# A change to a kernel

A Trainium2 kernel in Tile. Each change is traced through the code before it is run; then its result is given, and at the end why.

## The inputs

From the reference program:

~~~python
D_MODEL = 2048
BATCH = 1
SEQ = 512
DEPTH = 1
CHUNK = 64
N_MIXERS = 2
EPS = 1e-6
SSM_EXPAND = 2
D_INNER = SSM_EXPAND * D_MODEL
SSM_HEADDIM = 64
SSM_HEADS = D_INNER // SSM_HEADDIM
SSM_GROUPS = 8
SSM_HEADS_PER_GROUP = SSM_HEADS // SSM_GROUPS
SSM_STATE = 128
SSM_CONV = 4
SSD_CHUNK = CHUNK
CONV_DIM = D_INNER + 2 * SSM_GROUPS * SSM_STATE
SSM_IN = D_INNER + CONV_DIM + SSM_HEADS
DT_MIN = 1e-3
DT_MAX = 1e-1
POOL_EXPAND = 2
D_POOL = POOL_EXPAND * D_MODEL
POOL_WINDOWS = (2, 4, 8, 16)
POOL_GROUPS = len(POOL_WINDOWS)
POOL_GROUP_DIM = D_POOL // POOL_GROUPS
kernel_name = "hybrid_ssd_multiscale_pool_trunk"
_drawn_inputs = setup_inputs
def setup_inputs(seed: int = 0) -> dict:
    key = jax.random.key(seed)
    ks = jax.random.split(key, 20)
    n_a = (DEPTH + N_MIXERS - 1) // N_MIXERS
    n_b = DEPTH // N_MIXERS
    f32 = jnp.float32
    x = jax.random.normal(ks[0], (BATCH, SEQ, D_MODEL), f32)
    ln_g = 1.0 + 0.05 * jax.random.normal(ks[1], (DEPTH, D_MODEL), f32)
    final_g = 1.0 + 0.05 * jax.random.normal(ks[2], (D_MODEL,), f32)
    ssm_w_in = jax.random.normal(ks[3], (n_a, D_MODEL, SSM_IN), f32) * D_MODEL ** -0.5
    ssm_conv_w = jax.random.normal(ks[4], (n_a, SSM_CONV, CONV_DIM), f32) * SSM_CONV ** -0.5
    ssm_conv_b = 0.01 * jax.random.normal(ks[5], (n_a, CONV_DIM), f32)
    u_dt = jax.random.uniform(ks[6], (n_a, SSM_HEADS), f32)
    dt0 = jnp.exp(u_dt * (np.log(DT_MAX) - np.log(DT_MIN)) + np.log(DT_MIN))
    ssm_dt_bias = dt0 + jnp.log(-jnp.expm1(-dt0))
    ssm_a_log = jnp.log(jax.random.uniform(ks[7], (n_a, SSM_HEADS), f32, 1.0, 16.0))
    ssm_d = 1.0 + 0.1 * jax.random.normal(ks[8], (n_a, SSM_HEADS), f32)
    ssm_norm_g = 1.0 + 0.05 * jax.random.normal(ks[9], (n_a, D_INNER), f32)
    ssm_w_out = jax.random.normal(ks[10], (n_a, D_INNER, D_MODEL), f32) * D_INNER ** -0.5
    pool_w_in = jax.random.normal(ks[11], (n_b, D_MODEL, 2 * D_POOL), f32) * D_MODEL ** -0.5
    pool_w_group = jax.random.normal(ks[12], (n_b, POOL_GROUPS, POOL_GROUP_DIM, POOL_GROUP_DIM), f32) * POOL_GROUP_DIM ** -0.5
    pool_scale = 1.0 + 0.1 * jax.random.normal(ks[13], (n_b, D_POOL), f32)
    pool_w_out = jax.random.normal(ks[14], (n_b, D_POOL, D_MODEL), f32) * D_POOL ** -0.5
    return {"x": x, "ln_g": ln_g, "final_g": final_g,
            "ssm_w_in": ssm_w_in, "ssm_conv_w": ssm_conv_w, "ssm_conv_b": ssm_conv_b,
            "ssm_dt_bias": ssm_dt_bias, "ssm_a_log": ssm_a_log, "ssm_d": ssm_d,
            "ssm_norm_g": ssm_norm_g, "ssm_w_out": ssm_w_out,
            "pool_w_in": pool_w_in, "pool_w_group": pool_w_group,
            "pool_scale": pool_scale, "pool_w_out": pool_w_out}
def setup_inputs(seed=0):
    import zlib
    import numpy as np
    out = dict(_drawn_inputs(seed))
    spreads = {}
    factors = {'ssm_conv_b': 5.767}
    for name, (base, spread) in spreads.items():
        noise = np.random.default_rng([zlib.crc32(name.encode()), seed]).standard_normal(out[name].shape)
        drawn = base * np.exp(spread * noise) if base else spread * noise
        out[name] = __import__('jax').numpy.asarray(drawn.astype(out[name].dtype))
    for name, factor in factors.items():
        out[name] = (out[name] * factor).astype(out[name].dtype)
    return out
~~~

## The kernel

This version passes the check below.

~~~python
from contextlib import ExitStack
import numpy as np
import concourse.bass as bass
import concourse.tile as tile
from concourse import mybir
from concourse._compat import with_exitstack
from concourse.masks import make_identity
F32 = mybir.dt.float32
F32R = mybir.dt.float32r
AF = mybir.ActivationFunctionType
ALU = mybir.AluOpType
MANUAL = {mybir.EngineType.PE, mybir.EngineType.SP, mybir.EngineType.Pool}
P = 128
L = 512
DM = 2048
KT = DM // P
DI = 4096
G = 8
H = 64
HD = 64
NC = L // P
UPG = 4
NU = G * UPG
EPS = 1e-6
KH = KT // 2
LH = L // 2
@with_exitstack
def mamba_layer(ctx: ExitStack, tc: tile.TileContext, d: dict, out: bass.AP):
    nc = tc.nc
    V, S, T, Q = nc.vector, nc.scalar, nc.tensor, nc.gpsimd
    sl = slice(None)
    ctx.enter_context(tc.manual_schedule(engines=MANUAL))
    urgent = tc.high_priority
    const = ctx.enter_context(tc.tile_pool(name="const", bufs=1))
    wp = ctx.enter_context(tc.tile_pool(name="wp", bufs=3))
    dram = ctx.enter_context(tc.tile_pool(name="dram", bufs=1, space=bass.MemoryType.DRAM))
    def psum(name, bufs):
        return tc.tile_pool(name=name, bufs=bufs, space=bass.MemoryType.PSUM)
    ps_mm = ctx.enter_context(psum("ps_mm", 2))
    ph1 = ExitStack()
    sp = ph1.enter_context(tc.tile_pool(name="ssd", bufs=1))
    edge = ctx.enter_context(tc.tile_pool(name="edge", bufs=1, side="right"))
    edge.tile([P, 8], F32, name="edge")
    phx = ExitStack()
    xp = phx.enter_context(tc.tile_pool(name="xhat", bufs=1, side="right"))
    ps_q = ph1.enter_context(psum("ps_q", 1))
    ps_s = ph1.enter_context(psum("ps_s", 2))
    ps_tr = ph1.enter_context(psum("ps_tr", 1))
    ps_yd = ph1.enter_context(psum("ps_yd", 1))
    ps_yo = ph1.enter_context(psum("ps_yo", 1))
    lng = const.tile([P, KT], F32, name="lng")
    S.dma_start(lng, d["lng"])
    one = const.tile([P, 1], F32, name="one")
    V.memset(one, 1.0)
    S.activation(one, one, AF.Identity)
    par = const.tile([P, 48 * 5 + 2 * NU], F32, name="par")
    convw = par[:, 0:192].rearrange("p (t k) -> p t k", k=4)
    convb = par[:, 192:240]
    dskip = par[:, 240:240 + NU]
    ng = par[:, 240 + NU:240 + 2 * NU]
    dab = const.tile([P, 2 * H], F32, name="dab")
    dtb, expa = dab[:, 0:H], dab[:, H:2 * H]
    RB = {"ra": 3, "rb": 1, "rc": 2}
    def load_piece(src, shape, name="ra"):
        raw = wp.tile(shape, F32, name=name, bufs=RB[name])
        nc.sync.dma_start(raw, src)
        return raw
    def split_piece(raw, shape, pool, names=("hi", "lo"), bufs=None):
        hi = pool.tile(shape, F32R, name=names[0], bufs=bufs)
        lo = pool.tile(shape, F32R, name=names[1], bufs=bufs)
        S.copy(out=hi, in_=raw)
        V.tensor_tensor(out=lo, in0=raw, in1=hi, op=ALU.subtract)
        return hi, lo
    def rsqrt_small(dst, ssq, pool, n, width, tag, bufs=1):
        v = pool.tile([P, width], F32, name=f"{tag}_v", bufs=bufs)
        V.tensor_scalar(out=v, in0=ssq, scalar1=1.0 / n, scalar2=EPS, op0=ALU.mult, op1=ALU.add)
        r = pool.tile([P, width], F32, name=f"{tag}_r", bufs=bufs)
        S.activation(r, v, AF.Sqrt)
        V.reciprocal(r, r)
        t = pool.tile([P, width], F32, name=f"{tag}_t", bufs=bufs)
        V.tensor_tensor(out=t, in0=r, in1=r, op=ALU.mult)
        V.tensor_tensor(out=t, in0=t, in1=v, op=ALU.mult)
        V.tensor_scalar(out=t, in0=t, scalar1=-0.5, scalar2=1.5, op0=ALU.mult, op1=ALU.add)
        V.tensor_tensor(out=dst, in0=r, in1=t, op=ALU.mult)
    yscr = [dram.tile([P, UPG, L], F32, name=f"yscr{g}") for g in range(G)]
    cscr = dram.tile([H, L], F32, name="cscr")
    escr = dram.tile([H, 2 * P], F32, name="escr")
    NPL = 8
    seq = [(("B", 0), ("C", 0))]
    for u in range(NU):
        if u % UPG == 2 and u + 2 < NU:
            seq.append((("B", u // UPG + 1), ("C", u // UPG + 1)))
        seq.append((("x", u), ("z", u)))
    plain = [s for pair in (seq[0], seq[1], seq[2], seq[3]) for s in pair]
    quads = [pair if pair[0][0] == "B" else pair[::-1] for pair in seq[NPL // 2:]]
    tile_of = {"z": 0, "x": 32, "B": 64, "C": 72}
    QS = 28
    at = {s: i * KT for i, s in enumerate(plain)}
    for i, pair in enumerate(quads):
        for s in pair:
            at[s] = NPL * KT + i * QS
    END = NPL * KT + len(quads) * QS
    WSH = [P, 8, P]
    OSH = [P, 2, L]
    def every(*pairs):
        return [(s, pairs) for s in range(4)]
    blocks = [[(0, (0,))] + every(0, 1)[1:] + [(0, (1, 2))] + every(2)[1:], (2, 3), every(3, 12), (4, 5),
              every(13), every(14, 15)]
    wo_order = [(p, s) for blk in blocks[:-1] if type(blk) is list for s, pairs in blk for p in pairs]
    def n_pieces(blk):
        return sum(len(pairs) for _, pairs in blk) if type(blk) is list else 0
    QSH = [P, 4, LH]
    base = [END]
    for i, blk in enumerate(blocks):
        late = 4 if i == 0 or type(blocks[i - 1]) is tuple else 0
        base.append(base[-1] + (4 * QS if type(blk) is tuple else 8 * n_pieces(blk) + late))
    def wo_src(p, s):
        return d["wo"][p // 2, s, :, p % 2 * 2:p % 2 * 2 + 2, :]
    pieces = {}
    opieces = {}
    rtag = ("ra", "ra", "rb", "rc")
    def w_half(s, half):
        kind, i = s
        return d["wi"][tile_of[kind] + i, :, half * 8:half * 8 + 8, :]
    def get_piece(n):
        if n < 2 * NPL and n not in pieces:
            pieces[n] = split_piece(load_piece(w_half(plain[n // 2], n % 2), WSH, rtag[n % 4]), WSH, wp)
    def get_out(n, name="ra"):
        if n < len(wo_order) and n not in opieces:
            opieces[n] = split_piece(load_piece(wo_src(*wo_order[n]), OSH, name), OSH,
                                     *((op, ("oh", "ol")) if n % 4 == 3 else (wp,)))
    xh = xp.tile([P, KT, L], F32R, name="xh")
    xl = xp.tile([P, KT, L], F32R, name="xl")
    SSH = [P, 4, LH]
    xr = sp.tile([P, L + 48], F32, name="xr")
    def load_x(k2):
        raw = xp.tile([P, 2, L], F32, name=f"s{k2}")
        n = 2 if k2 else 1
        for j in range(0, 2, n):
            nc.sync.dma_start(raw[:, j:j + n, :], d["xT"][:, 2 * k2 + j:2 * k2 + j + n, :])
        return raw
    def split_x(k2, raw):
        for j in range(2):
            k = 2 * k2 + j
            S.activation(xh[:, k, :], raw[:, j, :], AF.Identity, scale=lng[:, k:k + 1])
            V.scalar_tensor_tensor(out=xl[:, k, :], in0=raw[:, j, :], scalar=lng[:, k:k + 1],
                                   in1=xh[:, k, :].bitcast(F32), op0=ALU.mult, op1=ALU.subtract)
    sx = const.tile([P, L], F32, name="sx")
    ssq = const.tile([P, 2 * NC], F32, name="ssq")
    def square_x(i):
        raw = xp.tile([P, DM // 2], F32, name=f"s{8 + i % 4}")
        nc.sync.dma_start(raw, d["x"][i // 2 * P:(i // 2 + 1) * P, (i % 2) * (DM // 2):(i % 2 + 1) * (DM // 2)])
        S.activation(raw, raw, AF.Square, accum_out=ssq[:, i:i + 1])
    def mm_k(ps, w, k8, k):
        hi, lo = w
        for n, (a, b) in enumerate(((hi, xh), (hi, xl), (lo, xh))):
            for c in (slice(0, LH), slice(LH, L)):
                T.matmul(ps[:, c], a[:, k8, :], b[:, k, c], start=k == 0 and n == 0 and c.start == 0,
                         stop=k == KT - 1 and n == 2 and c.stop == L, skip_group_check=True)
    ps_bc = [ps_yo.tile([P, L], F32, name="yo"), ps_yd.tile([P, L], F32, name="yd")]
    w0, raws, xraw, dts = {}, {}, {}, {}
    def bc_raw(t, half):
        raws[t, half] = wp.tile(WSH, F32, name=rtag[2 * half + t], bufs=RB[rtag[2 * half + t]])
        names, bufs = (("h1h", "h1l"), 1) if t and half else (("hi", "lo"), None)
        w0[t, half] = [wp.tile(WSH, F32R, name=n, bufs=bufs) for n in names]
    def bc_load(t, half, c):
        nc.sync.dma_start(raws[t, half][:, c, :], w_half(plain[t], half)[:, c, :])
    def bc_split(t, half, c):
        raw, (hi, lo) = raws[t, half], w0[t, half]
        S.copy(out=hi[:, c, :], in_=raw[:, c, :])
        V.tensor_tensor(out=lo[:, c, :], in0=raw[:, c, :], in1=hi[:, c, :], op=ALU.subtract)
    q0, q1 = slice(0, 4), slice(4, 8)
    for t in range(2):
        bc_raw(t, 0)
    bc_load(0, 0, q0)
    xraw[0] = load_x(0)
    bc_load(1, 0, q0)
    xraw[1] = load_x(1)
    bc_load(0, 0, q1)
    bc_load(1, 0, q1)
    xraw[2] = load_x(2)
    for k in range(KT):
        if k == 0:
            bc_split(0, 0, q0)
            split_x(0, xraw[0])
            bc_split(1, 0, q0)
        elif k % 2 == 0:
            split_x(k // 2, xraw[k // 2])
        if k >= 8:
            square_x(k - 8)
        if k == 2:
            for t in range(2):
                bc_split(t, 0, q1)
            xraw[3] = load_x(3)
        if k == 4:
            for t in range(2):
                bc_raw(t, 1)
                bc_load(t, 1, sl)
                if t == 0:
                    xraw[4] = load_x(4)
            xraw[5] = load_x(5)
        if k == 6:
            for t in range(2):
                bc_split(t, 1, q0)
            xraw[6] = load_x(6)
            xraw[7] = load_x(7)
        if k == 8:
            for t in range(2):
                bc_split(t, 1, q1)
        if k == 10:
            nc.sync.dma_start(par, d["par"])
            get_piece(4)
            wd = xp.tile([P, KT, HD], F32, name="s0")
            nc.sync.dma_start(wd, d["wdt"])
            nc.sync.dma_start(dab, d["dab"].partition_broadcast(P))
        if k == 12:
            get_piece(5)
        for t in range(2):
            mm_k(ps_bc[t], w0[t, k // 8], k % 8, k)
    ident = const.tile([P, P], F32, name="ident")
    make_identity(nc, ident)
    mask = const.tile([P, 3, P], F32, name="mask")
    Q.memset(mask, 1.0)
    for i in (0, 1):
        Q.affine_select(out=mask[:, i, :], in_=mask[:, i, :], compare_op=ALU.is_ge, fill=0.0, base=0,
                        pattern=[[1, P]], channel_multiplier=-1)
    tri = mask[:, 0, :]
    ones = const.tile([P, P], F32, name="ones")
    Q.memset(ones, 1.0)
    Q.memset(xr[:, 0:3], 0.0)
    rtok = const.tile([P, NC], F32, name="rtok")
    rbc = const.tile([P, L], F32, name="rbc")
    def x_norm():
        st4 = const.tile([P, NC], F32, name="st4")
        V.tensor_tensor(out=st4, in0=ssq[:, 0::2], in1=ssq[:, 1::2], op=ALU.add)
        rsqrt_small(rtok, st4, const, DM, NC, "rx")
        diag = sp.tile([P, NC, P], F32, name="z", bufs=2)
        for c in range(NC):
            V.tensor_scalar(out=diag[:, c, :], in0=ident, scalar1=rtok[:, c:c + 1], scalar2=None, op0=ALU.mult)
        def rest():
            prb = ps_tr.tile([P, L], F32, name="tr")
            for c in range(NC):
                T.matmul(prb[:, c * P:(c + 1) * P], ones, diag[:, c, :], start=True, stop=True)
            V.tensor_copy(out=rbc, in_=prb)
        return rest
    dt = const.tile([P, NC, H], F32, name="dt")
    cs = const.tile([P, NC, H], F32, name="cs")
    nwl = const.tile([P, NC, H], F32, name="nwl")
    win = const.tile([P, 2, H], F32, name="win")
    dts["raw"] = wd
    def dt_load():
        wd = dts["raw"]
        wa = [sp.tile([P, KT // 2, P], F32R, name=n) for n in ("csb", "m")]
        for i in range(2):
            c = slice(i * 8, i * 8 + 8)
            S.copy(out=wa[i][:, :, 0:H], in_=wd[:, c, :])
            V.tensor_tensor(out=wa[i][:, :, H:P], in0=wd[:, c, :], in1=wa[i][:, :, 0:H], op=ALU.subtract)
        dts["w"] = wa
    def dt_mm():
        ps = ps_tr.tile([P, L], F32, name="tr")
        for k in range(KT):
            w = dts["w"][k // 8][:, k % 8, :]
            T.matmul(ps, w, xh[:, k, :], start=k == 0, stop=False)
            T.matmul(ps, w, xl[:, k, :], start=False, stop=k == KT - 1)
        dr = sp.tile([P, L], F32, name="sn")
        with urgent():
            V.tensor_tensor(out=dr, in0=ps, in1=rbc, op=ALU.mult)
        dts["r"] = dr
    def dt_softplus():
        pt = ps_tr.tile([P, NC, P], F32, name="tr")
        for c in range(NC):
            T.transpose(pt[:, c, :], dts["r"][:, c * P:(c + 1) * P], ident)
        t0 = sp.tile([P, NC, H], F32, name="z", bufs=2)
        t1 = sp.tile([P, NC, H], F32, name="bt", bufs=2)
        t2 = sp.tile([P, NC, H], F32, name="z", bufs=2)
        with urgent():
            V.tensor_tensor(out=t0, in0=pt[:, :, 0:H], in1=dtb.unsqueeze(1).to_broadcast([P, NC, H]), op=ALU.add)
            V.tensor_tensor(out=t0, in0=pt[:, :, H:P], in1=t0, op=ALU.add)
        V.scalar_tensor_tensor(out=t1, in0=t0, scalar=-1.0, in1=t0, op0=ALU.mult, op1=ALU.max)
        S.activation(t1, t1, AF.Exp, scale=-1.0)
        V.tensor_scalar(out=t2, in0=t1, scalar1=2.0, scalar2=None, op0=ALU.add)
        V.reciprocal(t2, t2)
        V.tensor_tensor(out=t1, in0=t1, in1=t2, op=ALU.mult)
        V.tensor_tensor(out=t2, in0=t1, in1=t1, op=ALU.mult)
        q = sp.tile([P, NC, H], F32, name="bt", bufs=2)
        V.tensor_scalar(out=q, in0=t2, scalar1=1.0 / 17, scalar2=None, op0=ALU.mult)
        for n in (15, 13, 11, 9, 7, 5, 3):
            V.scalar_tensor_tensor(out=q, in0=q, scalar=1.0 / n, in1=t2, op0=ALU.add, op1=ALU.mult)
        V.scalar_tensor_tensor(out=q, in0=q, scalar=1.0, in1=t1, op0=ALU.add, op1=ALU.mult)
        V.tensor_scalar(out=t0, in0=t0, scalar1=0.0, scalar2=None, op0=ALU.max)
        V.scalar_tensor_tensor(out=dt, in0=q, scalar=2.0, in1=t0, op0=ALU.mult, op1=ALU.add)
        S.activation(expa, expa, AF.Exp)
        V.scalar_tensor_tensor(out=t1, in0=dt, scalar=-1.0, in1=expa.unsqueeze(1).to_broadcast([P, NC, H]),
                               op0=ALU.mult, op1=ALU.mult)
        dts["a"] = t1
    def dt_cumul():
        pc = ps_tr.tile([P, NC, H], F32, name="tr")
        T.matmul(pc, tri, dts["a"], start=True, stop=True)
        with urgent():
            V.tensor_copy(out=cs, in_=pc)
    def dt_sums():
        pl = ps_tr.tile([P, NC, H], F32, name="tr")
        T.matmul(pl, ones, dts["a"], start=True, stop=True)
        with urgent():
            V.tensor_tensor(out=nwl, in0=pl, in1=cs, op=ALU.subtract)
            V.tensor_tensor(out=win[:, 0, :], in0=nwl[:, 0, :], in1=pl[:, 1, :], op=ALU.add)
        V.tensor_copy(out=win[:, 1, :], in_=nwl[:, 1, :])
        S.activation(win, win, AF.Exp)
    def dt_spread():
        pct = ps_tr.tile([H, NC, P], F32, name="tr")
        for c in range(NC):
            T.transpose(pct[:, c, :], cs[:, c, :], ident)
        cst = sp.tile([H, NC, P], F32, name="sn")
        with urgent():
            V.tensor_copy(out=cst, in_=pct)
        nc.sync.dma_start(cscr, cst.rearrange("h c l -> h (c l)"))
        ec = sp.tile([H, 2, P], F32, name="m")
        S.activation(ec[:, 0, :], cst[:, 2, :], AF.Exp)
        S.activation(ec[:, 1, :], cst[:, 3, :], AF.Exp, bias=cst[:, 2, P - 1:P])
        nc.sync.dma_start(escr, ec.rearrange("h c l -> h (c l)"))
    def conv_silu(t, name):
        ca = sp.tile([P, L], F32, name=name, bufs=2)
        V.tensor_scalar(out=ca, in0=xr[:, 3:L + 3], scalar1=convw[:, t, 3:4], scalar2=convb[:, t:t + 1],
                        op0=ALU.mult, op1=ALU.add)
        for k in range(3):
            V.scalar_tensor_tensor(out=ca, in0=xr[:, k:k + L], scalar=convw[:, t, k:k + 1], in1=ca,
                                   op0=ALU.mult, op1=ALU.add)
        with urgent():
            S.activation(ca, ca, AF.Silu)
        return ca
    def normed(ps):
        V.tensor_tensor(out=xr[:, 3:L + 3], in0=ps, in1=rbc, op=ALU.mult)
    def split(src, shape, name, bufs=1):
        hi = sp.tile(shape, F32R, name=name + "h", bufs=bufs)
        lo = sp.tile(shape, F32R, name=name + "l", bufs=bufs)
        S.copy(out=hi, in_=src)
        V.tensor_tensor(out=lo, in0=src, in1=hi, op=ALU.subtract)
        return hi, lo
    gr = [dict() for _ in range(G)]
    un = [dict() for _ in range(NU)]
    def g_b(g):
        gr[g]["B"] = conv_silu(32 + g, "bc")
    def g_bt(g):
        pbt = ps_tr.tile([P, 2, P], F32, name="tr")
        for c in range(2):
            T.transpose(pbt[:, c, :], gr[g]["B"][:, c * P:(c + 1) * P], ident)
        Bt = sp.tile([P, 2, P], F32, name="bt", bufs=2)
        with urgent():
            S.copy(out=Bt, in_=pbt)
        gr[g]["Bt"] = Bt
    def g_c(g):
        gr[g]["C"] = conv_silu(40 + g, "bc")
        gr[g]["Cs"] = split(gr[g]["C"][:, LH:L], [P, LH], "cst", 2)
    def g_cb(g, i):
        if i == 0:
            gr[g]["cbm"] = sp.tile([P, 2, 3, P], F32, name="cbm")
        B, C = gr[g]["B"], gr[g]["C"]
        pcb = (ps_yo if i else ps_yd).tile([P, 3, P], F32, name="yo" if i else "yd")
        s0 = slice(i * 2 * P, i * 2 * P + P)
        s1 = slice(i * 2 * P + P, (i + 1) * 2 * P)
        T.matmul(pcb[:, 0::2, :], B[:, s0], C[:, i * 2 * P:(i + 1) * 2 * P], start=True, stop=True)
        T.matmul(pcb[:, 1, :], B[:, s1], C[:, s1], start=True, stop=True)
        with urgent():
            V.tensor_tensor(out=gr[g]["cbm"][:, i], in0=pcb, in1=mask, op=ALU.mult)
    def u_load(u):
        csb = sp.tile([P, 2, L], F32, name="csb")
        nc.sync.dma_start(csb, cscr[2 * u:2 * u + 2, :].partition_broadcast(P))
        ecs = sp.tile([P, 2 * P], F32, name="ecs", bufs=3)
        for hh in range(2):
            nc.sync.dma_start(ecs[hh * HD:hh * HD + HD, :], escr[2 * u + hh, :].partition_broadcast(HD))
        un[u]["csb"], un[u]["ecs"] = csb, ecs
    def u_decay(u):
        csb, h0, cbm = un[u]["csb"], 2 * u, gr[u // UPG]["cbm"]
        m = sp.tile([P, 2, 6, P], F32, name="m")
        for i in range(2):
            for hh in range(2):
                h = h0 + hh
                la = csb[:, hh, i * 2 * P:i * 2 * P + P]
                lb = csb[:, hh, i * 2 * P + P:(i + 1) * 2 * P]
                S.activation(m[:, i, hh, :], la, AF.Relu, scale=-1.0, bias=cs[:, 2 * i, h:h + 1])
                S.activation(m[:, i, 2 + hh, :], lb, AF.Relu, scale=-1.0, bias=cs[:, 2 * i + 1, h:h + 1])
                S.activation(m[:, i, 4 + hh, :], lb, AF.Exp, bias=nwl[:, 2 * i, h:h + 1])
        S.activation(m[:, :, 0:4, :], m[:, :, 0:4, :], AF.Exp, scale=-1.0)
        m6 = m.rearrange("p c (b h) l -> p (c b) h l", h=2)
        V.tensor_tensor(out=m6, in0=m6, op=ALU.mult,
                        in1=cbm.rearrange("p c b l -> p (c b) l").unsqueeze(2).to_broadcast([P, 6, 2, P]))
        un[u]["m"] = m
    def u_x(u):
        un[u]["xs"] = conv_silu(u, "xs")
    def u_xt(u):
        xs, h0 = un[u]["xs"], 2 * u
        pt = ps_tr.tile([P, NC, 2, HD], F32, name="tr")
        for c in range(NC):
            T.transpose(pt[:, c], xs[:, c * P:(c + 1) * P], ident)
        xd = sp.tile([P, NC, 2, HD], F32, name="xd")
        with urgent():
            V.tensor_tensor(out=xd, in0=pt, in1=dt[:, :, h0:h0 + 2].unsqueeze(3).to_broadcast([P, NC, 2, HD]),
                            op=ALU.mult)
        xw = sp.tile([P, 2, 2, HD], F32, name="xw")
        V.tensor_tensor(out=xw, in0=xd[:, 0:2],
                        in1=win[:, :, h0:h0 + 2].unsqueeze(3).to_broadcast([P, 2, 2, HD]), op=ALU.mult)
        un[u]["xd"], un[u]["xw"] = xd, xw
    def u_state(u):
        pyo = ps_yo.tile([P, 3, P], F32, name="yo")
        Bt, xw = gr[u // UPG]["Bt"], un[u]["xw"]
        for c in range(2):
            T.matmul(pyo[:, 2, :], Bt[:, c, :], xw[:, c].rearrange("p h d -> p (h d)"), start=c == 0, stop=c == 1)
        if u == 0:
            sp.tile([P, 16], F32, name="gap")
        with urgent():
            un[u]["sts"] = split(pyo[:, 2, :], [P, P], "sts")
        un[u]["pyo"] = pyo
    def u_yd(u):
        pyd = ps_yd.tile([P, 2, 2 * P], F32, name="yd")
        xs, x, m = un[u]["xs"], un[u]["xd"], un[u]["m"]
        for i in range(2):
            for hh in range(2):
                r = slice(hh * HD, hh * HD + HD)
                T.matmul(pyd[r, i, :], x[:, 2 * i, hh, :], m[:, i, hh::4, :],
                         start=i == 0, stop=False, skip_group_check=True)
            for hh in range(2):
                r = slice(hh * HD, hh * HD + HD)
                T.matmul(pyd[r, i, P:2 * P], x[:, 2 * i + 1, hh, :], m[:, i, 2 + hh, :],
                         start=False, stop=i == 1, skip_group_check=True)
        y = xs
        V.scalar_tensor_tensor(out=y, in0=xs, scalar=dskip[:, u:u + 1], in1=pyd.rearrange("p c l -> p (c l)"),
                               op0=ALU.mult, op1=ALU.add)
        un[u]["y"], un[u]["pyd"] = y, pyd.rearrange("p c l -> p (c l)")
    def u_yo(u):
        y, ecs, z = un[u]["y"], un[u]["ecs"], un[u]["z"]
        pyo = un[u]["pyo"].rearrange("p b l -> p (b l)")[:, 0:2 * P]
        (ah, al), (bh, bl) = un[u]["sts"], gr[u // UPG]["Cs"]
        T.matmul(pyo, ah, bh, start=True, stop=False)
        T.matmul(pyo, ah, bl, start=False, stop=False)
        T.matmul(pyo, al, bh, start=False, stop=True)
        V.tensor_tensor(out=ecs, in0=pyo, in1=ecs, op=ALU.mult)
        V.tensor_tensor(out=y[:, 2 * P:L], in0=y[:, 2 * P:L], in1=ecs, op=ALU.add)
        V.tensor_tensor(out=z, in0=y, in1=z, op=ALU.mult)
        nc.sync.dma_start(yscr[u // UPG][:, u % UPG, :], z)
        if u == 0:
            S.activation(sx, z, AF.Square)
        else:
            y2 = un[u]["pyd"]
            S.activation(y2, z, AF.Square)
            V.tensor_tensor(out=sx, in0=sx, in1=y2, op=ALU.add)
    lo_, hi_ = slice(0, LH), slice(LH, L)
    form = {}
    def x_forms(g, j):
        k = 4 * g + 2 * j
        n1, n2 = [(sp if n in ("csb", "m") else wp).tile([P, 2, L], F32, name=n, bufs=1)
                  for n in (("csb", "m"), ("h1h", "h1l"))[j]]
        for n, k0 in ((n1, k), (n2, KH + k)):
            nc.sync.dma_start(n, d["xT"][:, k0:k0 + 2, :])
            for i in range(2):
                S.activation(n[:, i, :], n[:, i, :], AF.Identity, scale=lng[:, k0 + i:k0 + i + 1])
        if j == 0:
            for f, s in ((1, 0), (2, 4), (4, 8)):
                form[f, g] = [xp.tile(SSH, F32R, name=f"s{s + 2 * g + i}") for i in range(2)]
        jj = slice(2 * j, 2 * j + 2)
        t = wp.tile([P, 2, 2, LH], F32, name="rc", bufs=2)
        t1, t2 = t[:, 0], t[:, 1]
        def put(f, t):
            hi, lo = [x[:, jj, :] for x in form[f, g]]
            S.copy(out=hi, in_=t)
            V.tensor_tensor(out=lo, in0=t, in1=hi, op=ALU.subtract)
        V.tensor_tensor(out=t1, in0=n2[:, :, hi_], in1=n1[:, :, hi_], op=ALU.subtract)
        V.scalar_tensor_tensor(out=t2, in0=t1, scalar=-1.0, in1=n1[:, :, lo_], op0=ALU.mult, op1=ALU.subtract)
        put(1, t1)
        V.scalar_tensor_tensor(out=t1, in0=t2, scalar=-1.0, in1=n2[:, :, lo_], op0=ALU.mult, op1=ALU.subtract)
        put(2, t2)
        put(4, t1)
    def x_form3(j):
        kk = slice(2 * j, 2 * j + 2)
        h, lo = xh[:, kk, hi_], xl[:, kk, hi_]
        t = xr[:, 3:L + 3].rearrange("p (k l) -> p k l", k=2)
        V.tensor_tensor(out=t, in0=xh[:, kk, lo_], in1=h, op=ALU.subtract)
        V.tensor_tensor(out=t, in0=t, in1=xl[:, kk, lo_], op=ALU.add)
        V.tensor_tensor(out=t, in0=t, in1=lo, op=ALU.subtract)
        S.copy(out=h, in_=t)
        V.tensor_tensor(out=lo, in0=t, in1=h, op=ALU.subtract)
    def q_src(n, half, tile_):
        if n < len(quads):
            return w_half(quads[n][tile_], half), WSH
        i, s = divmod(n - len(quads), 4)
        return d["wq"][oquads[i][half], s, tile_], QSH
    def q_split(n, f, own=False):
        raw = qs[n][f]
        with urgent() if n >= len(quads) else ExitStack():
            qs[n, f] = split_piece(raw, WSH if n < len(quads) else QSH, wp, *((("h1h", "h1l"), 1) if own else ()))
    def q_load(n, f, half, tile_, name):
        qs.setdefault(n, {})[f] = load_piece(*q_src(n, half, tile_), name)
    def q_fetch(n, f, old, half, tile_):
        raw = qs[n][old]
        nc.gpsimd.dma_start(raw, q_src(n, half, tile_)[0], accum_op=ALU.add)
        qs[n][f] = raw
    def q_add(n, f, old, other):
        raw = qs[n][old]
        V.tensor_tensor(out=raw, in0=raw, in1=qs[n][other], op=ALU.add)
        qs[n][f] = raw
    qs = {}
    oquads = [blk for blk in blocks if type(blk) is tuple]
    def q_events(n, b, last, e=0, t1=0, lone=False):
        for o, f, a in ((-38 - e, q_load, ("R11", 0, 0, "ra")), (-23 - e, q_split, ("R11", True)),
                        (-23 - e, q_fetch, ("T1", "R11", 0, 1)), (-3 - e // 2 - t1, q_split, ("T1",)),
                        (-12 - e // 2, q_load, ("R22", 1, 1, "rc")), (1 - e // 2, q_add, ("T2", "T1", "R22")),
                        *(((5, q_split, ("R22",)), (9, q_split, ("T2",))) if lone else
                          ((5, q_split, ("T2",)), (9, q_split, ("R22",)))),
                        (-8, q_load, ("R21", 1, 0, "rc")), (12, q_add, ("T4", "T2", "R21")),
                        (13, q_split, ("R21",)),
                        (-7, q_load, ("R12", 0, 1, "rb")), (-7, q_fetch, ("T3", "R12", 1, 1)),
                        (17, q_split, ("T3",)), (23 if last else 29, q_split, ("T4",))):
            add(b + o, f, n, *a)
    def operand(f, k):
        if f in (1, 2, 4):
            return [x[:, k % 4, :] for x in form[f, k // 4]]
        k0, tt = {11: (0, lo_), 3: (0, hi_), 12: (KH, lo_), 22: (KH, hi_)}[f]
        return [x[:, k0 + k, tt] for x in (xh, xl)]
    def product(ps, w, f, first, step):
        for k in range(KH):
            if k % 2 == 0:
                run(step + k // 2)
            hi, lo = w()
            ah, al = operand(f, k)
            T.matmul(ps, hi[:, k, :], ah, start=first and k == 0, stop=False, skip_group_check=True)
            T.matmul(ps, hi[:, k, :], al, start=False, stop=False, skip_group_check=True)
            T.matmul(ps, lo[:, k, :], ah, start=False, stop=k == KH - 1, skip_group_check=True)
    def gate(u, ps, first=False):
        z = sp.tile([P, L], F32, name="z", bufs=2)
        with urgent() if first else ExitStack():
            V.tensor_tensor(out=z, in0=ps, in1=rbc, op=ALU.mult)
        S.activation(z, z, AF.Silu)
        un[u]["z"] = z
    def pair(n, prev):
        b = NPL * KT + n * QS
        (kp, ip), (kq, iq) = quads[n]
        s_, r_ = ps_s.tile([P, L], F32, name="S")[:, lo_], ps_q.tile([P, LH], F32, name="R")
        sn = sp.tile([P, 2, LH], F32, name="sn")
        zq = xr[:, 3:L + 3]
        W = lambda f: lambda: qs[n, f]
        A = ps_mm.tile([P, L], F32, name="mm")
        def first(step):
            product(s_, W("R11"), 11, True, step)
            with urgent():
                S.copy(out=A[:, lo_], in_=s_)
        def second(step):
            product(r_, W("T1"), 1, True, step)
            with urgent():
                S.copy(out=sn[:, 1, :], in_=r_)
        if prev:
            first(b)
            second(b + 4)
            prev(b + 8)
        else:
            second(b)
            first(b + 4)
            for i in range(8, 12):
                run(b + i)
        def third(step):
            product(r_, W("R22"), 4, False, step)
        def fourth(step):
            product(s_, W("T2"), 2, False, step)
            with urgent():
                S.copy(out=sn[:, 0, :], in_=s_)
        for f, step in zip((fourth, third) if prev else (third, fourth), (b + 12, b + 16)):
            f(step)
        with urgent():
            V.tensor_tensor(out=zq[:, lo_], in0=r_, in1=sn[:, 0, :], op=ALU.add)
        product(A[:, lo_], W("R21"), 12, False, b + 20)
        product(s_, W("T3"), 3, False, b + 24)
        with urgent():
            V.tensor_tensor(out=zq[:, hi_], in0=s_, in1=sn[:, 1, :], op=ALU.add)
            S.copy(out=A[:, hi_], in_=s_)
        V.scalar_tensor_tensor(out=zq, in0=zq, scalar=-1.0, in1=rbc, op0=ALU.mult, op1=ALU.mult)
        (g_c if kq == "C" else u_x)(iq)
        def last(step):
            product(A[:, hi_], W("T4"), 22, False, step)
            if kp == "B":
                with urgent():
                    normed(A)
                g_b(ip)
            else:
                gate(ip, A, True)
            qs.pop(n)
        return last
    ev = {}
    def add(step, f, *a):
        ev.setdefault(step, []).append((f, a))
    for g in range(1, G):
        for i in range(2):
            add(at["x", 4 * g] + 34, g_cb, g, i)
        add(at["x", 4 * g] + 34, g_bt, g)
    steps = {0: [66, 71, 63, 75, 87, 92], 1: [56, 65, 50, 68, 86, 92], NU - 1: [36, 46, 44, 65, 65, 71]}
    for u in range(NU):
        w = steps.get(u, [42, 54, 44, 72, 72, 78])
        for f in (3, 4, 5, 0, 2, 1):
            add(at["x", u] + w[f], (u_load, u_decay, u_xt, u_state, u_yd, u_yo)[f], u)
    for n in range(len(quads)):
        q_events(n, NPL * KT + n * QS, n == len(quads) - 1, 0 if n else 14, lone=not n)
    for i in range(4):
        add(49 + 7 * i, x_forms, i // 2, i % 2)
        add(114 + 4 * i, x_form3, i)
    def run(step):
        for f, a in ev.pop(step, ()):
            f(*a)
    def finish(n, ps):
        kind, i = plain[n]
        if kind == "z":
            gate(i, ps)
        else:
            normed(ps)
            {"B": g_b, "C": g_c, "x": u_x}[kind](i)
    def split_y(yr, k, h, lo):
        S.activation(h, yr, AF.Identity, scale=ng[:, k:k + 1])
        V.scalar_tensor_tensor(out=lo, in0=yr, scalar=ng[:, k:k + 1], in1=h.bitcast(F32), op0=ALU.mult,
                               op1=ALU.subtract)
    YB = {0: "h1", 1: "ya", 2: "yb", 3: "ya", 12: "yb", 13: "ya", 14: "yb", 15: "yc"}
    def load_y(p):
        n = YB[p]
        pool = wp if n == "h1" else op if n == "ya" else fp
        early = p in (0, 2)
        yr = (wp if early else op).tile([P, 2, L], F32, name="ra" if early else "yr", bufs=RB["ra"] if early else 2)
        nc.sync.dma_start(yr, yscr[p // 2][:, p % 2 * 2:p % 2 * 2 + 2, :])
        h, lo = [pool.tile([P, 2, L], F32R, name=n + c, bufs=1) for c in "hl"]
        for j in range(2):
            split_y(yr[:, j, :], 2 * p + j, h[:, j, :], lo[:, j, :])
        ys[p] = h, lo
    ys = {}
    add(END - QS + 8, load_y, 0)
    add(END - 9, get_out, 0, "rc")
    add(END - 4, get_out, 1, "rb")
    b0 = 2 * KT
    st = {}
    def norm_a():
        with urgent():
            st["rest"] = x_norm()
    def norm_b():
        with urgent():
            st["rest"]()
        finish(0, ps_bc[0])
        finish(1, ps_bc[1])
        finish(2, st["x0"])
    add(b0 + 3, dt_load)
    add(b0 + 10, norm_a)
    add(b0 + 16, norm_b)
    add(b0 + 18, dt_mm)
    add(b0 + 44, g_bt, 0)
    add(b0 + 26, dt_softplus)
    add(b0 + 37, g_cb, 0, 0)
    add(b0 + 37, g_cb, 0, 1)
    add(b0 + 59, dt_cumul)
    add(b0 + 62, dt_sums)
    add(b0 + 64, dt_spread)
    for n in range(2, NPL):
        ps = None
        for k in range(KT):
            if k % 8 == 0:
                get_piece(2 * n + k // 8 + 2)
            run(n * KT + k)
            if ps is None:
                ps = (ps_mm.tile([P, L], F32, name="mm") if n % 2 == 0 else
                      ps_s.tile([P, L], F32, name="S"))
            mm_k(ps, pieces[2 * n + k // 8], k % 8, k)
            if k % 8 == 7:
                del pieces[2 * n + k // 8]
        if n == 2:
            st["x0"] = ps
        else:
            finish(n, ps)
    prev = None
    for n in range(len(quads)):
        prev = pair(n, prev)
    step = END
    yform = {}
    yraw = {}
    def y_fetch(i, j):
        yraw[i, j] = n1, n2 = [op.tile([P, 2, L], F32, name="yr", bufs=2) for _ in range(2)]
        for n, g in zip((n1, n2), oquads[i]):
            nc.sync.dma_start(n, yscr[g][:, 2 * j:2 * j + 2, :])
            for k in range(2):
                kk = 4 * g + 2 * j + k
                S.activation(n[:, k, :], n[:, k, :], AF.Identity, scale=ng[:, kk:kk + 1])
    def y_forms(i, j):
        n1, n2 = yraw.pop((i, j))
        if j == 0:
            if i == 0:
                op.tile([P, 16], F32, name="gap")
            for f in YF:
                yform[i, f] = [op.tile(QSH, F32R, name=f"f{f}{c}") for c in "hl"]
            if i == 0:
                op.tile([P, 32], F32, name="gap1")
        jj = slice(2 * j, 2 * j + 2)
        t = fp.tile([P, 2, 2, LH], F32, name="yt")
        t1, t2 = t[:, 0], t[:, 1]
        def put(f, t):
            hi, lo = [x[:, jj, :] for x in yform[i, f]]
            S.copy(out=hi, in_=t)
            V.tensor_tensor(out=lo, in0=t, in1=hi, op=ALU.subtract)
        put(11, n1[:, :, lo_])
        V.tensor_tensor(out=t1, in0=n2[:, :, hi_], in1=n1[:, :, hi_], op=ALU.subtract)
        put(1, t1)
        V.scalar_tensor_tensor(out=t2, in0=t1, scalar=-1.0, in1=n1[:, :, lo_], op0=ALU.mult, op1=ALU.subtract)
        V.tensor_tensor(out=n1[:, :, hi_], in0=n1[:, :, lo_], in1=n1[:, :, hi_], op=ALU.subtract)
        V.scalar_tensor_tensor(out=t1, in0=t2, scalar=-1.0, in1=n2[:, :, lo_], op0=ALU.mult, op1=ALU.subtract)
        put(4, t1)
        put(2, t2)
        put(12, n2[:, :, lo_])
        put(3, n1[:, :, hi_])
        put(22, n2[:, :, hi_])
    YF = (11, 1, 4, 2, 12, 3, 22)
    def oproduct(ps, i, w, f, first, step):
        yh, yl = yform[i, f]
        for t in range(2):
            tt = slice(t * P, (t + 1) * P)
            for k in range(4):
                if k % 2 == 0:
                    run(step + 2 * t + k // 2)
                hi, lo = w()
                st, en = first and t == 0 and k == 0, k == 3
                T.matmul(ps[:, t, :], yh[:, k, tt], hi[:, k, :], start=st, stop=False, skip_group_check=True)
                T.matmul(ps[:, t, :], yl[:, k, tt], hi[:, k, :], start=False, stop=False, skip_group_check=True)
                T.matmul(ps[:, t, :], yh[:, k, tt], lo[:, k, :], start=False, stop=en, skip_group_check=True)
    def opair(i, s, b, prev):
        n = len(quads) + 4 * i + s
        s_, r_ = [ps_o.tile([P, 2, LH], F32, name="mm") for _ in range(2)]
        W = lambda f: lambda: qs[n, f]
        c = [slice(s * L + h * LH, s * L + h * LH + LH) for h in range(2)]
        p0, p1 = acc[:, 0:2, c[0]], acc[:, 2:4, c[0]]
        q0, q1 = acc[:, 0:2, c[1]], acc[:, 2:4, c[1]]
        A0 = ps_mm.tile([P, 2, LH], F32, name="mm")
        def first(step):
            oproduct(s_, i, W("R11"), 11, True, step)
            with urgent():
                S.copy(out=A0, in_=s_)
        def second(step):
            oproduct(r_, i, W("T1"), 1, True, step)
            with urgent():
                V.tensor_tensor(out=q1, in0=q1, in1=r_, op=ALU.subtract)
        if prev:
            first(b)
            second(b + 4)
            prev(b + 8)
        else:
            second(b)
            first(b + 4)
            for k in range(8, 12):
                run(b + k)
        def third(step):
            oproduct(r_, i, W("R22"), 4, False, step)
            V.tensor_tensor(out=q0, in0=q0, in1=r_, op=ALU.subtract)
        def fourth(step):
            oproduct(s_, i, W("T2"), 2, False, step)
            with urgent():
                V.tensor_tensor(out=q0, in0=q0, in1=s_, op=ALU.subtract)
        for f, at_ in zip((fourth, third) if prev else (third, fourth), (b + 12, b + 16)):
            f(at_)
        oproduct(A0, i, W("R21"), 12, False, b + 20)
        V.tensor_tensor(out=p0, in0=p0, in1=A0, op=ALU.add)
        oproduct(s_, i, W("T3"), 3, False, b + 24)
        A1 = ps_mm.tile([P, 2, LH], F32, name="mm")
        with urgent():
            S.copy(out=A1, in_=s_)
        V.tensor_tensor(out=q1, in0=q1, in1=s_, op=ALU.subtract)
        def last(step):
            oproduct(A1, i, W("T4"), 22, False, step)
            V.tensor_tensor(out=p1, in0=p1, in1=A1, op=ALU.add)
            qs.pop(n)
        return last
    def mm_o(ps, w, y, t, first, last):
        tt = slice(t * P, (t + 1) * P)
        for k in range(2):
            hi, lo, yh, yl = w[0][:, k, :], w[1][:, k, :], y[0][:, k, tt], y[1][:, k, tt]
            T.matmul(ps, yh, hi, start=first and k == 0, stop=False)
            T.matmul(ps, yh, lo, start=False, stop=False)
            T.matmul(ps, yl, hi, start=False, stop=last and k == 1)
    def y_norm():
        pssq = ps_tr.tile([P, L], F32, name="tr")
        for c in range(NC):
            T.matmul(pssq[:, c:c + 1], sx[:, c * P:(c + 1) * P], ones[:, 0:1], start=True, stop=True)
        rsqrt_small(ry, pssq[:, 0:NC], const, DI, NC, "ry")
        V.tensor_scalar(out=rms, in0=pssq[:, 0:NC], scalar1=1.0 / DI, scalar2=EPS, op0=ALU.mult, op1=ALU.add)
        V.tensor_tensor(out=rms, in0=rms, in1=ry, op=ALU.mult)
    ry = const.tile([P, NC], F32, name="ry")
    rms = const.tile([P, NC], F32, name="rms")
    add(max(ev) + 8, y_norm)
    wlast = []
    def residual(t, s):
        xt = fp.tile([P, L], F32, name="xt", bufs=2)
        nc.sync.dma_start(xt, d["x"][t * P:(t + 1) * P, s * L:(s + 1) * L])
        a = acc[:, t, s * L:(s + 1) * L]
        V.scalar_tensor_tensor(out=a, in0=xt, scalar=rms[:, t:t + 1], in1=a, op0=ALU.mult, op1=ALU.add)
    def last_piece(i):
        raw = load_piece(wo_src(14 + i % 2, i // 2), OSH)
        hi, lo = [op.tile(OSH, F32R, name=f"f{YF[i]}{c}" if i < 7 else "o" + c) for c in "hl"]
        S.copy(out=hi, in_=raw)
        V.tensor_tensor(out=lo, in0=raw, in1=hi, op=ALU.subtract)
        wlast.append((hi, lo))
    m = 0
    for i, blk in enumerate(blocks):
        if type(blk) is tuple:
            for s in range(4):
                q_events(len(quads) + 4 * m + s, base[i] + s * QS, s == 3, 0, 3 if s == 0 else 0, s == 0)
            for j in range(2):
                add(base[i] - ((50, 32), (54, 32))[m][j], y_fetch, m, j)
                add(base[i] - ((39, 24), (47, 24))[m][j], y_forms, m, j)
            m += 1
    sb = [i for i, blk in enumerate(blocks) if type(blk) is tuple]
    for i in range(16):
        add(base[sb[0]] + 4 + 16 * i, residual, i % 4, i // 4)
    for st, p in ((base[1] + 80, 3), (base[1] + 90, 12), (base[3] + 60, 13),
                  (base[3] + 80, 14), (base[4] + 8, 15)):
        add(st, load_y, p)
    for i in range(7):
        add(base[4] - QS + 5 + 5 * i, last_piece, i)
    for i in sb:
        n0 = sum(n_pieces(b) for b in blocks[:i])
        add(base[i + 1] - 9, get_out, n0, "rc")
        add(base[i + 1] - 4, get_out, n0 + 1, "rb")
    first = [ps_s.tile([P, L], F32, name="S"), ps_mm.tile([P, L], F32, name="mm")]
    for t in range(2):
        for k in range(2):
            run(step)
            step += 1
        mm_o(first[t], opieces[0], ys[0], t, True, True)
    prev(step)
    prev = None
    step += 4
    phx.close()
    op = ctx.enter_context(tc.tile_pool(name="op", bufs=1, side="right"))
    acc = op.tile([P, NC, DM], F32, name="acc")
    ps_o = None
    fp = None
    n0 = 0
    m = 0
    for kb, blk in enumerate(blocks[:-1]):
        if type(blk) is tuple:
            assert step == base[kb], (step, base[kb])
            for s in range(4):
                prev = opair(m, s, step, prev)
                step += QS
            m += 1
            continue
        end = n0 + n_pieces(blk) + (n_pieces(blocks[kb + 1]) if kb + 2 < len(blocks) else 0)
        for s, pairs in blk:
            ps = [None] * NC
            for p in pairs:
                for n in range(n0 + 1, min(n0 + 4, end)):
                    get_out(n)
                if kb == 0 and n0 == 0:
                    load_y(1)
                for t in range(NC):
                    if p == pairs[0]:
                        ps[t] = first.pop(0) if first else (ps_o or (ps_s, ps_mm)[t % 2]).tile(
                            [P, L], F32, name="mm" if ps_o or t % 2 else "S")
                    if kb or n0 or t > 1:
                        for k in range(2):
                            run(step)
                            step += 1
                        mm_o(ps[t], opieces[n0], ys[p], t, p == pairs[0], p == pairs[-1])
                    if p == pairs[-1]:
                        a = acc[:, t, s * L:(s + 1) * L]
                        with urgent():
                            if kb == 0 and 0 in pairs:
                                S.copy(out=a, in_=ps[t])
                            else:
                                V.tensor_tensor(out=a, in0=ps[t], in1=a, op=ALU.add)
                    if prev and t > 0:
                        prev(step)
                        step += 4
                        prev = None
                del opieces[n0]
                n0 += 1
                if n0 == 7:
                    ph1.close()
                    ps_o = ctx.enter_context(psum("ps_o", 6))
                    fp = ctx.enter_context(tc.tile_pool(name="fp", bufs=1))
                    load_y(2)
                    fg = fp.tile([P, DM], F32, name="fg")
                    nc.sync.dma_start(fg, d["fg"].partition_broadcast(P))
    assert not ev, ev
    last_piece(7)
    for t in range(NC):
        ss = fp.tile([P, 4], F32, name="ss", bufs=2)
        for s in range(4):
            ps = ps_o.tile([P, L], F32, name="mm")
            for i in range(2):
                mm_o(ps, wlast[2 * s + i], ys[14 + i], t, i == 0, i == 1)
            a = acc[:, t, s * L:(s + 1) * L]
            V.tensor_tensor(out=a, in0=ps, in1=a, op=ALU.add)
            sq = fp.tile([P, L], F32, name="sq", bufs=2)
            S.activation(sq, a, AF.Square, scale=ry[:, t:t + 1], accum_out=ss[:, s:s + 1])
            V.tensor_tensor(out=acc[:, max(t - 1, 0), s * L:(s + 1) * L], in0=a, in1=fg[:, s * L:(s + 1) * L],
                            op=ALU.mult)
        xg = acc[:, max(t - 1, 0), :]
        s1 = fp.tile([P, 1], F32, name="s1", bufs=2)
        V.tensor_reduce(out=s1, in_=ss, axis=mybir.AxisListType.X, op=ALU.add)
        ro = fp.tile([P, 1], F32, name="ro", bufs=2)
        rsqrt_small(ro, s1, fp, DM, 1, "ro", 2)
        V.tensor_tensor(out=ro, in0=ro, in1=ry[:, t:t + 1], op=ALU.mult)
        n = 2 if t < NC - 1 else 4
        for i in range(n):
            c = slice(i * (DM // n), (i + 1) * (DM // n))
            if i < n - 1:
                V.tensor_scalar(out=xg[:, c], in0=xg[:, c], scalar1=ro, scalar2=None, op0=ALU.mult)
            else:
                S.activation(xg[:, c], xg[:, c], AF.Identity, scale=ro)
            (nc.sync, nc.scalar)[i // (n - 1)].dma_start(out[t * P:(t + 1) * P, c], xg[:, c])
def layout(x, ln_g, final_g, w_in, conv_w, conv_b, dt_bias, a_log, dsk, norm_g, w_out):
    c = np.ascontiguousarray
    w = w_in[0]
    return {
        "x": c(x[0]),
        "xT": c(x[0].T.reshape(KT, P, L).transpose(1, 0, 2)),
        "lng": c(ln_g[0].reshape(KT, P).T),
        "fg": c(final_g),
        "wi": c(w[:, :10240].reshape(KT, P, 80, P).transpose(2, 1, 0, 3)),
        "wdt": c(w[:, 10240:].reshape(KT, P, H).transpose(1, 0, 2)),
        "par": c(np.concatenate([conv_w[0].reshape(4, 48, P).transpose(2, 1, 0).reshape(P, 192),
                                 conv_b[0].reshape(48, P).T, np.repeat(dsk[0], HD).reshape(NU, P).T,
                                 norm_g[0].reshape(NU, P).T], axis=1)),
        "dab": c(np.concatenate([dt_bias[0], a_log[0]])),
        "wq": c(w_out[0].reshape(G, 4, P, 4, 2, L // 2).transpose(0, 3, 4, 2, 1, 5)),
        "wo": c(w_out[0].reshape(G, 4, P, 4, L).transpose(0, 3, 2, 1, 4)),
    }
def kernel(x, ln_g, final_g, ssm_w_in, ssm_conv_w, ssm_conv_b, ssm_dt_bias, ssm_a_log, ssm_d,
           ssm_norm_g, ssm_w_out, **unused):
    import concourse.bacc as bacc
    from concourse.bass_utils import run_bass_kernel_spmd
    arrays = layout(*[np.asarray(a) for a in (x, ln_g, final_g, ssm_w_in, ssm_conv_w, ssm_conv_b,
                                              ssm_dt_bias, ssm_a_log, ssm_d, ssm_norm_g, ssm_w_out)])
    nc = bacc.Bacc("TRN2", target_bir_lowering=False, num_devices=1, dynamic_dma_scratch_size=1024)
    d = {n: nc.dram_tensor(f"in_{n}", a.shape, mybir.dt.from_np(a.dtype), kind="ExternalInput").ap()
         for n, a in arrays.items()}
    out = nc.dram_tensor("out", (L, DM), F32, kind="ExternalOutput").ap()
    with tile.TileContext(nc) as tc:
        mamba_layer(tc, d, out)
    r = run_bass_kernel_spmd(nc, [{f"in_{n}": a for n, a in arrays.items()}], core_ids=[0])
    return r.results[0]["out"].reshape(1, L, DM)
~~~

## The check

Each version is built for the chip and then run in the instruction-level simulator with its race detector on. The run must end, and the outputs must be finite and agree with the reference within bounds. A version can fail by a data race, a semaphore race, a deadlock, NaN or inf, wrong values, a read of memory that it has not written, or a refusal by the build. The simulator fills memory that was never written with NaN and refuses most reads of bytes that still belong to an earlier tile. Tile gives a tile its slot at its first write; tiles of one tag take their slots in the order in which the code first writes them, while other ready work may be reordered; a deadlock over slots is found when the kernel is built. The race detector takes semaphore waits and drains, with what follows from them, as order. Queue order serves between TensorE's matmuls and transposes, except in the row-tile case below; on another engine it does not order a compute instruction's write after an earlier compute instruction's read, whatever the distance. It also counts as data races, when nothing orders them, two engines on one PSUM bank and 32-partition quadrant, reads included; two matmuls from different row tiles of one tiling mode into one bank and quadrant; and two Pool instructions in which different Q7 cores both read or both write the same 16 partitions, the cores being counted from each operand's start partition. A wait on an engine's compute instruction covers its earlier compute instructions. Most reads of SBUF or PSUM bytes last written under another tensor's name are refused, padding included.

## Change 1, to the kernel above

~~~diff
--- before.py
+++ after.py
@@ -118,16 +118,22 @@
         return d["wo"][p // 2, s, :, p % 2 * 2:p % 2 * 2 + 2, :]
     pieces = {}
     opieces = {}
+    oraw = {}
     rtag = ("ra", "ra", "rb", "rc")
     def w_half(s, half):
         kind, i = s
         return d["wi"][tile_of[kind] + i, :, half * 8:half * 8 + 8, :]
     def get_piece(n):
         if n < 2 * NPL and n not in pieces:
-            pieces[n] = split_piece(load_piece(w_half(plain[n // 2], n % 2), WSH, rtag[n % 4]), WSH, wp)
+            raw = load_piece(w_half(plain[n // 2], n % 2), WSH, rtag[n % 4])
+            if 1:
+                pieces[n] = split_piece(raw, WSH, wp)
+    def out_load(n, name):
+        oraw[n] = load_piece(wo_src(*wo_order[n]), OSH, name)
     def get_out(n, name="ra"):
         if n < len(wo_order) and n not in opieces:
-            opieces[n] = split_piece(load_piece(wo_src(*wo_order[n]), OSH, name), OSH,
+            raw = oraw.pop(n) if n in oraw else load_piece(wo_src(*wo_order[n]), OSH, name)
+            opieces[n] = split_piece(raw, OSH,
                                      *((op, ("oh", "ol")) if n % 4 == 3 else (wp,)))
     xh = xp.tile([P, KT, L], F32R, name="xh")
     xl = xp.tile([P, KT, L], F32R, name="xl")
@@ -535,7 +541,7 @@
         (kp, ip), (kq, iq) = quads[n]
         s_, r_ = ps_s.tile([P, L], F32, name="S")[:, lo_], ps_q.tile([P, LH], F32, name="R")
         sn = sp.tile([P, 2, LH], F32, name="sn")
-        zq = xr[:, 3:L + 3]
+        zq = sn.rearrange("p h l -> p (h l)") if n == 0 else xr[:, 3:L + 3]
         W = lambda f: lambda: qs[n, f]
         A = ps_mm.tile([P, L], F32, name="mm")
         def first(step):
@@ -570,7 +576,7 @@
         with urgent():
             V.tensor_tensor(out=zq[:, hi_], in0=s_, in1=sn[:, 1, :], op=ALU.add)
             S.copy(out=A[:, hi_], in_=s_)
-        V.scalar_tensor_tensor(out=zq, in0=zq, scalar=-1.0, in1=rbc, op0=ALU.mult, op1=ALU.mult)
+        V.scalar_tensor_tensor(out=xr[:, 3:L + 3], in0=zq, scalar=-1.0, in1=rbc, op0=ALU.mult, op1=ALU.mult)
         (g_c if kq == "C" else u_x)(iq)
         def last(step):
             product(A[:, hi_], W("T4"), 22, False, step)
@@ -589,9 +595,9 @@
         for i in range(2):
             add(at["x", 4 * g] + 34, g_cb, g, i)
         add(at["x", 4 * g] + 34, g_bt, g)
-    steps = {0: [66, 71, 63, 75, 87, 92], 1: [56, 65, 50, 68, 86, 92], NU - 1: [36, 46, 44, 65, 65, 71]}
+    steps = {0: [66, 71, 63, 104, 104, 114], 1: [56, 76, 72, 112, 112, 118], NU - 1: [36, 50, 48, 65, 65, 71]}
     for u in range(NU):
-        w = steps.get(u, [42, 54, 44, 72, 72, 78])
+        w = steps.get(u, [46 if u > 2 and u % UPG == 2 else 46, 58, 48, 76, 76, 82])
         for f in (3, 4, 5, 0, 2, 1):
             add(at["x", u] + w[f], (u_load, u_decay, u_xt, u_state, u_yd, u_yo)[f], u)
     for n in range(len(quads)):
@@ -627,7 +633,8 @@
     ys = {}
     add(END - QS + 8, load_y, 0)
     add(END - 9, get_out, 0, "rc")
-    add(END - 4, get_out, 1, "rb")
+    add(END - 7, out_load, 1, "rb")
+    add(END - 4, get_out, 1)
     b0 = 2 * KT
     st = {}
     def norm_a():
~~~

### Trace

1. Hunks in diff order.
 - `oraw`, `out_load` and the new `get_out` separate the DMA load of an output piece from its split. Tags touched are `rb` (1 buffer), `ra` and `rc`. `get_piece` gains `if 1:`.
 - `zq` in `pair` becomes a view of `sn` when `n == 0`. The final scalar_tensor_tensor now writes `xr[:, 3:L + 3]` explicitly.
 - `steps` and the default `w` move u_load, u_decay, u_xt, u_state, u_yd and u_yo. Tags touched include csb, ecs, m, xd, xw, stsh/stsl, xs and z, with PSUM yo, yd and tr.
 - The event `get_out, 1, "rb"` at END-4 becomes `out_load` at END-7 and `get_out, 1` at END-4.

2. Step numbers. `seq` begins BC0, x0z0, x1z1, BC1, so `plain` holds 8 entries: x0 at 32, z0 at 48, x1 at 64, C1 at 112. Quads start at 128 with stride 28: x2 128, x3 156, x4 184, x5 212, BC2 240, x6 268, x7 296, x8 324. There are 40-4 = 36 quads, so END = 128+36*28 = 1136 and x31 is at 1108. The order within one step is that of the `add` calls: group events for g >= 1, then units by rising u, each as state, yd, yo, load, xt, decay, then quad events.

3. New unit times (load, decay, xt, state, yd, yo).
 - u0: 98, 103, 95, 136, 136, 146.
 - u1: 120, 140, 136, 176, 176, 182.
 - u2: 174, 186, 176, 204, 204, 210.
 - u3: 202, 214, 204, 232, 232, 238.
 - u30 (1080): 1126, 1138, 1128, 1156, 1156, 1162.
 - u31: 1144, 1158, 1156, 1173, 1173, 1179.
 All six stages keep their data order. State and yd follow xt, yd follows decay, decay follows load, and yo is last.

4. Does u1's xt overwrite xd and xw, one buffer each, before u0 has used them? Both fall on step 136. u0's events were added first, so `u_state(0)` and `u_yd(0)` are emitted before `u_xt(1)`. The same tie occurs at 176 (u1 then u2), 204 (u2 then u3), generally at+76 against at+28+48, and at 1156 for u30 and u31. The earlier unit is always first, so each slot's last reader precedes the next writer in code order.

5. m and csb, one buffer each. m: u0 yd 136, u1 decay 140; u1 yd 176, u2 decay 186; generically yd +76 against next decay +86; u30 yd 1156, u31 decay 1158. csb: u0 decay 103, u1 load 120; u1 decay 140, u2 load 174; generically +58 against +74; u30 1138, u31 1144. The reader always comes first. ecs has 3 buffers: u3's load at 202 needs u0's, released at 146; generically the load three units on is at +130 or later against yo +82.

6. xs, two buffers, is the tight one, because `y = xs` stays live until u_yo. `u_x(iq)` comes after the T3 product, whose last `run` is b+27. u_x(2) follows 155, with u0's yo at 146. u_x(3) follows 183, with u1's yo at 182. u_x(4) follows 211, with u2's at 210. Generically at+56+27 = at+83 against at+82. Margins of one step suffice, because `run(step + k // 2)` for k=6 precedes the `u_x` call.

7. z, two buffers: z2 is gated in `last` after run(167) and needs z0, whose uses end in yo at 146. z3 comes after 195 and needs z1, ended at 182. Generically the gate two units later falls after +95, against +82. z31 is gated after run(1143), ahead of yo 1179.

8. PSUM yo and yd, one buffer each. `pyo` lives from state to yo, and `pyd` is reused as `y2` in yo. Does `g_cb`, which takes both tags, fall inside such an interval? For g=1 it is at 218, between u2's yo 210 and u3's state 232. For g=2 it is at 358, between u6's 350 and u7's 372. Generically at[x4g]+34 sits between +26 and +48. For g=0 it is at 69, ahead of 136. Unit intervals [136,146], [176,182], [204,210] do not overlap. In `u_yo` the start flag clears the bank's written-bits, but columns 256 to 383 were already evacuated through `sts`; `split` is emitted in u_state.

9. Group buffers. cbm (1) is rewritten at 218 after u3's decay at 214, and at 358 after u7's at 354. Generically +58 against +62. Bt (2): Bt1 at 218 while Bt0 serves u3 until 232; softplus's t1 and q are long finished, so a slot is free. Bt2 at 358 needs Bt0, ended at 232. Cs (2): the split for C2 comes after 267 and needs Cs0, last read at 238; C3 after 407 needs Cs1, last read at 378. The `bc` tiles end at g_cb and g_bt, whose times did not move.

10. Does the later `u_state(0)` reorder pool tags such as `gap` and sts? Between 107 and 136 no new `sp` tag first appears, since sn, csb, ecs, cbm, xd, xw, cst and z all came earlier. Sizes are unchanged, so no space sum is needed.

11. The `sn` view. `sn.rearrange("p h l -> p (h l)")` gives 512 contiguous columns, so `zq[:, lo_]` is `sn[:, 0, :]` and `zq[:, hi_]` is `sn[:, 1, :]`. The lo add reads sn half 0 and writes it in place; the hi add does so with half 1. Neither half is needed in its old form later. Each add has one PSUM input, `r_` or `s_`, as VectorE permits. The last op takes `zq` and `rbc`, both SBUF at partition 0, and writes all 512 xr columns, which `conv_silu` reads at 3..514. The pad `xr[:, 0:3]` keeps its zeros. For n>0 the operation is the former in-place one. Is the pad after conv for C1 still safe? The write to xr after C1's taps is a tracked write-after-read, and Tile generates that wait. Pair 1's `sn` slot waits for pair 0's final op, emitted earlier.

12. `out_load` at 1129 takes the single `rb` slot. Its previous user, the last quad's R12/T3 raw, is split at 1108+17 = 1125, so the release precedes in code order. The T3 raw is not read again: T4 is made from T2 and R21 in other buffers. `get_out(1)` at 1132 pops `oraw[1]` and splits it, with n%4 = 1, into `wp`. OSH and WSH both hold 1024 floats. No `get_out(1)` comes between, and the later loops find it in `opieces`. SP waiting at 1129 depends only on earlier PE, ACT, DVE and Pool work, so no cycle arises.

13. End of phase. Are all events run before `ph1.close()`? The close is at n0 = 7, step 1136+56+4 = 1196. u31's yo is at 1179, and `max(ev) + 8` still gives 1187 for y_norm. u30's 1156 and 1162 lie in the ordinary run range, so `assert not ev` holds. DRAM: `load_y(0)` at 1116 reads units 0 and 1, written at 146 and 182; y_fetch reads groups 2 to 5, all written earlier; units 28 to 31 are read after base[3].

14. `get_piece` with `if 1:` does what it did before.

15. Weighing: every moved stage keeps its slot's last use ahead of the next first write. The riskiest new access is u_x(3)'s reuse of u1's xs slot, closed by yo at 182 being run before the call that follows run(183). The forecast is a pass; what remains is an unforeseen scheduler interaction on ACT or DVE, whose order is not manual.

Verdict before the run: it passes the check (chance of passing: 87 in 100).

### Result

The version passed the check.

## Why change 1 passed

A near version deadlocked:

~~~text
DeadlockException: Deadlock detected!
Tile csb_10958 (needed by I-10959, InstDMACopy from kernel.py::373) is waiting for a slot of tag 'csb' (without tag= or offset=, a tile's tag is its name) of pool 'ssd' (bufs=1); all of that tag's slots are held by csb_10936.
Tile z_11222 (needed by I-11223, InstTensorTensor from kernel.py::536) is waiting for a slot of tag 'z' (without tag= or offset=, a tile's tag is its name) of pool 'ssd' (bufs=2); all of that tag's slots are held by z_10650, z_10933.
If the tiles on a line above must be live at the same time, raise bufs= for their tag or give some of them another tag.
  line 941, in kernel: with tile.TileContext(nc) as tc:
~~~

From that version to this one:

~~~diff
--- before.py
+++ after.py
@@ -127,5 +127,5 @@
         if n < 2 * NPL and n not in pieces:
             raw = load_piece(w_half(plain[n // 2], n % 2), WSH, rtag[n % 4])
-            with urgent():
+            if 1:
                 pieces[n] = split_piece(raw, WSH, wp)
     def out_load(n, name):
@@ -596,7 +596,7 @@
             add(at["x", 4 * g] + 34, g_cb, g, i)
         add(at["x", 4 * g] + 34, g_bt, g)
-    steps = {0: [66, 71, 63, 104, 104, 114], 1: [56, 76, 72, 108, 108, 114], NU - 1: [36, 46, 44, 65, 65, 71]}
+    steps = {0: [66, 71, 63, 104, 104, 114], 1: [56, 76, 72, 112, 112, 118], NU - 1: [36, 50, 48, 65, 65, 71]}
     for u in range(NU):
-        w = steps.get(u, [12 if u > 2 and u % UPG == 2 else 42, 54, 44, 72, 72, 78])
+        w = steps.get(u, [46 if u > 2 and u % UPG == 2 else 46, 58, 48, 76, 76, 82])
         for f in (3, 4, 5, 0, 2, 1):
             add(at["x", u] + w[f], (u_load, u_decay, u_xt, u_state, u_yd, u_yo)[f], u)
~~~

The easiest break was the single `csb` slot. In the near version `u_load` had offset 12 for units with `u > 2 and u % UPG == 2`. For units 6 to 26 that is late enough, since a B/C quad widens the gap to 56 steps: u6 loads at 268+12 = 280, after u5's decay at 212+54 = 266.

Unit 30 has no such quad, because `u + 2 < NU` is false. So x29 is at 1052 and x30 at 1080, and u30 loads at 1092, before u29's load at 1094 and decay at 1106. Likely csb_10936 is u30's tile and csb_10958 u29's.

u30's decay at 1134 must free the slot, but it needs the `m` slot after u29, which cannot decay without csb. SP is in `MANUAL`, so u28's `yscr` store at 1102 stands behind the blocked load. Its z (likely z_10650) stays held with u29's, so u30's gate, z_11222, waits too. The pairing is likely; the message prints no units.

Now both arms are 46. u29 loads at 1098 and decays at 1110; u30 loads at 1126. Generally decay at +58 precedes the next load at +74 or later; the last pair is closer, u30's decay at 1138 against u31's load at 1144. The one-slot rule is in the message; the order comes from the code.

On a chip. No chip run of this version is shown, and a pass in the simulator leaves that open.

The trace in hindsight. The forecast was right. Step 5 decided it: decay "generically +58 against +74" for csb, which gives 1110 against 1126 for u29 and u30. Step 2 counted the missing quad correctly: 36 quads, x31 at 1108. Step 15 ranked the `xs` reuse, one step apart at 182 and 183, as riskiest; it is sound, but the near version failed at `csb`. The result settles the doubt left about ACT and DVE scheduling for this build and simulator run only.

To carry over. When a prefetch is moved in a modulo schedule over a one-slot tag, compare it with the previous unit's last read for the units whose spacing differs, here the last group, which has no extra quad.
